# A change to a kernel

A Trainium2 kernel in Tile. Each change is traced through the code before it is run; then its result is given, and at the end why.

## The inputs

From the reference program:

~~~python
D_MODEL = 1024
BATCH = 1
SEQ = 1024
DEPTH = 2
GRID_W = 64
CTX_LEN = 256
N_EVEN = (DEPTH + 1) // 2
N_ODD = DEPTH // 2
EPS = 1e-6
ML_HEADS = 4
ML_DK = 64
ML_DV = 128
ML_CHUNK = 64
SC_WIDTH = D_MODEL // 2
CONV_K = 3
HYB_SIZES = (ML_HEADS * ML_DK, ML_HEADS * ML_DK, ML_HEADS * ML_DV, ML_HEADS * ML_DV, 4 * ML_HEADS, SC_WIDTH, SC_WIDTH, SC_WIDTH)
HYB_IN = sum(HYB_SIZES)
HYB_OUT = ML_HEADS * ML_DV + SC_WIDTH
ATT_HEADS = 16
KV_HEADS = 4
HEAD_DIM = 64
ATT_IN = (ATT_HEADS + 2 * KV_HEADS) * HEAD_DIM
Q_BLOCK = 128
ROPE_THETA = 10000.0
MLP_HIDDEN = 4 * D_MODEL
kernel_name = "hybrid_mlstm_conv_gqa_dit_trunk"
_drawn_inputs = setup_inputs
def setup_inputs(seed: int = 0) -> dict:
    key = jax.random.key(seed)
    ks = jax.random.split(key, 20)
    nrm = lambda k, shape, s: jax.random.normal(k, shape, jnp.float32) * s
    d = D_MODEL
    ig_b = nrm(ks[11], (N_EVEN, 2, ML_HEADS), 0.1)
    fg_b = jnp.linspace(3.0, 6.0, ML_HEADS, dtype=jnp.float32)[None, None, :] + nrm(ks[12], (N_EVEN, 2, ML_HEADS), 0.1)
    return {
        "x": nrm(ks[0], (BATCH, SEQ, d), 1.0),
        "c": nrm(ks[1], (BATCH, d), 1.0),
        "ctx": nrm(ks[2], (BATCH, CTX_LEN, d), 1.0),
        "c_ctx": nrm(ks[3], (d,), 1.0),
        "ada_w": nrm(ks[4], (DEPTH, d, 6 * d), d ** -0.5),
        "ada_b": nrm(ks[5], (DEPTH, 6 * d), 0.02),
        "norm1_g": 1.0 + nrm(ks[6], (DEPTH, d), 0.05),
        "norm2_g": 1.0 + nrm(ks[7], (DEPTH, d), 0.05),
        "mlp_w1": nrm(ks[8], (DEPTH, d, MLP_HIDDEN), d ** -0.5),
        "mlp_w2": nrm(ks[9], (DEPTH, MLP_HIDDEN, d), MLP_HIDDEN ** -0.5),
        "hyb_w_in": nrm(ks[10], (N_EVEN, d, HYB_IN), d ** -0.5),
        "hyb_gate_b": jnp.stack([ig_b, fg_b], axis=2).reshape(N_EVEN, 4 * ML_HEADS),
        "mlstm_norm_g": 1.0 + nrm(ks[13], (N_EVEN, ML_HEADS * ML_DV), 0.05),
        "conv_w": nrm(ks[14], (N_EVEN, CONV_K, SC_WIDTH), CONV_K ** -0.5),
        "hyb_w_out": nrm(ks[15], (N_EVEN, HYB_OUT, d), HYB_OUT ** -0.5),
        "att_w_in": nrm(ks[16], (N_ODD, d, ATT_IN), d ** -0.5),
        "q_norm_g": 1.0 + nrm(ks[17], (N_ODD, HEAD_DIM), 0.05),
        "k_norm_g": 1.0 + nrm(ks[18], (N_ODD, HEAD_DIM), 0.05),
        "att_w_out": nrm(ks[19], (N_ODD, ATT_HEADS * HEAD_DIM, d), (ATT_HEADS * HEAD_DIM) ** -0.5),
    }
def setup_inputs(seed=0):
    import zlib
    import numpy as np
    out = dict(_drawn_inputs(seed))
    spreads = {}
    factors = {'mlstm_norm_g': 6.503, 'q_norm_g': 8.0, 'k_norm_g': 8.0}
    for name, (base, spread) in spreads.items():
        noise = np.random.default_rng([zlib.crc32(name.encode()), seed]).standard_normal(out[name].shape)
        drawn = base * np.exp(spread * noise) if base else spread * noise
        out[name] = __import__('jax').numpy.asarray(drawn.astype(out[name].dtype))
    for name, factor in factors.items():
        out[name] = (out[name] * factor).astype(out[name].dtype)
    return out
~~~

## The kernel

This version passes the check below. Parts that the changes do not touch are left out, as marked.

~~~python
from contextlib import ExitStack
from functools import partial
import numpy as np
import concourse.bass as bass
import concourse.tile as tile
from concourse import mybir
from concourse.masks import make_identity
from concourse._compat import with_exitstack
F32 = mybir.dt.float32
F32R = mybir.dt.float32r
AF = mybir.ActivationFunctionType
ALU = mybir.AluOpType
AX = mybir.AxisListType
PSUM = bass.MemoryType.PSUM
DRAM = bass.MemoryType.DRAM
P = 128
D = 1024
SEQ = 1024
CTX = 256
KT = D // P
TBS = [(0, 512), (512, 512), (1024, 256)]
EPS = 1e-6
NEG = -1.0e30
HIDDEN = 4096
KEYS = SEQ + CTX
NTT = KEYS // P
def rope_tables():
    half = 32
# ... lines 29 to 38 left out
def trunk(ctx, tc, a, out):
    nc = tc.nc
    sp, act, dve, pool, pe = nc.sync, nc.scalar, nc.vector, nc.gpsimd, nc.tensor
    def opened(name, bufs=1, space=None, side=None):
        kw = {"space": space} if space is not None else {}
        if side is not None:
            kw["side"] = side
        return tc.tile_pool(name=name, bufs=bufs, reuse_waits="tile", **kw)
    const = ctx.enter_context(opened("const"))
    act_pool = ctx.enter_context(opened("act", 4))
    raw_pool = ctx.enter_context(opened("raw", 3))
    hl_pool = ctx.enter_context(opened("hl", 8))
    wctx = ExitStack()
    ctx.callback(wctx.close)
    hc_pool = wctx.enter_context(opened("hc", 2))
    dram = ctx.enter_context(opened("dram", 1, DRAM))
# ... lines 55 to 57 left out
    def psum():
        return ps_pool.tile([P, 512], F32, name="ps", tag="ps")
    ident = const.tile([P, P], F32, name="ident")
    make_identity(nc, ident)
    ones_f = const.tile([P, P], F32, name="ones_f")
# ... lines 63 to 71 left out
    def split(hi, lo, src, hi_eng=None, lo_eng=None):
        (hi_eng or act.copy)(out=hi, in_=src)
        (lo_eng or pool).tensor_tensor(out=lo, in0=src, in1=hi.bitcast(F32), op=ALU.subtract)
    def load_raw(src, shape):
        r = raw_pool.tile([P] + shape, F32, name="raw", tag="raw")
        sp.dma_start(out=r, in_=src)
        return r
    def load_split(src, shape, lo_eng=None, r=None):
        r = r or load_raw(src, shape)
        hi = hl_pool.tile([P] + shape, F32R, name="whi", tag="hl")
        lo = hl_pool.tile([P] + shape, F32R, name="wlo", tag="hl")
        split(hi, lo, r, lo_eng=lo_eng)
        return hi, lo
    def kt_view(w, c0, n):
        return w[:, c0:c0 + n].rearrange("(kt p) c -> p kt c", p=P)
# ... lines 87 to 91 left out
    sp.dma_start(out=rows1[0:8, :], in_=vec_rows(a["c"][0]))
    sp.dma_start(out=rows1[8:16, :], in_=vec_rows(a["c_ctx"]))
    sp.dma_start(out=rows1[16:64, :], in_=vec_rows(a["ada_b"][0]))
    sp.dma_start(out=rows1[64:72, :], in_=vec_rows(a["norm1_g"][0]))
    sp.dma_start(out=rows1[72:80, :], in_=vec_rows(a["norm1_g"][1]))
    sp.dma_start(out=rows1[80:88, :], in_=vec_rows(a["norm2_g"][0]))
    sp.dma_start(out=rows1[88:96, :], in_=vec_rows(a["norm2_g"][1]))
    sp.dma_start(out=rows1[96:108, :], in_=a["conv_w"][0].rearrange("k (r p) -> (k r) p", p=P))
    rows2 = pre_pool.tile([48, P], F32, name="rows2")
    sp.dma_start(out=rows2, in_=vec_rows(a["ada_b"][1]))
# ... lines 102 to 117 left out
    n1g = [cols[:, 48:56], cols[:, 56:64]]
    n2g = [cols[:, 64:72], cols[:, 72:80]]
    convw = cols[:, 80:92].rearrange("p (k i) -> p k i", k=3)
    pre.close()
    mod = [const.tile([P, 48, 2], F32, name=f"mod{l}") for l in range(2)]
    def ada_chunks(layer, chunks, tiles, rows_of):
        for ch in chunks:
# ... lines 125 to 139 left out
            dve.tensor_tensor(
                out=mod[layer][:, ch * 4:ch * 4 + 4, :],
                in0=tp[:, 0:8].rearrange("p (i w) -> p i w", w=2),
                in1=ada_bias[layer][:, ch * 4:ch * 4 + 4].unsqueeze(2).broadcast_to([P, 4, 2]),
                op=ALU.add,
            )
            yield
    bigs = [act_pool.tile([P, KT, 512], F32, name="ada", tag="act") for _ in range(4)]
    def quarters():
        big = bigs.pop(0)
        for q in range(4):
            yield big[:, q * 2:q * 2 + 2]
# ... lines 152 to 163 stand in the diff
                        accs.append(p.tile([P, 512], F32, name=f"aacc{w}", tag=f"aacc{w}"))
                    for k in range(2):
                        kt = q * 2 + k
                        c = cvec[:, kt, w:w + 1]
                        if kt == 0:
                            dve.tensor_scalar(out=accs[w], in0=r[:, k, :], scalar1=c, scalar2=None, op0=ALU.mult)
                        else:
                            dve.scalar_tensor_tensor(out=accs[w], in0=r[:, k, :], scalar=c, in1=accs[w], op0=ALU.mult, op1=ALU.add)
                yield
            for w in w_of(ch):
                tp = psum()
# ... lines 175 to 180 left out
    def step(it, n=1):
        for _ in range(n):
            if next(it, "end") == "end":
                return
    def norm_cols(layer, which, g):
        t = const.tile([P, 8, 2], F32, name=f"ng{layer}{which}")
        lo = 8 if which == 1 else 32
        n = 1 if (layer, which) == (1, 2) else 2
        dve.scalar_tensor_tensor(
            out=t[:, :, 0:n], in0=mod[layer][:, lo:lo + 8, 0:n], scalar=1.0,
            in1=g.unsqueeze(2).broadcast_to([P, 8, n]), op0=ALU.add, op1=ALU.mult)
        return t
    def new_xT(p, n=3):
        return [p.tile([P, KT, TBS[b][1]], F32, name=f"xT{b}") for b in range(n)]
    xs = ExitStack()
    x_pool = xs.enter_context(opened("x", 1, side="right"))
    xT = new_xT(x_pool)
    def load_x(tt, raw=False):
        src = a["x"][0][tt * P:(tt + 1) * P, :] if tt < 8 else a["ctx"][0][(tt - 8) * P:(tt - 7) * P, :]
        r = raw_pool.tile([P, D], F32, name="xr", tag="raw") if raw else hl_pool.tile([P, D], F32, name="xr", tag="hl")
        sp.dma_start(out=r, in_=src)
        b, off = tt // 4, (tt % 4) * P
        for half in range(2):
            tp = psum()
            for i in range(4):
                kt = half * 4 + i
                pe.transpose(tp[:, i * P:(i + 1) * P], r[:, kt * P:(kt + 1) * P], ident)
            eng = dve.tensor_copy if half else act.copy
            eng(out=xT[b][:, half * 4:half * 4 + 4, off:off + P], in_=tp.rearrange("p (i t) -> p i t", i=4))
    def new_h(b):
        n = TBS[b][1]
        if b < 2:
# ... lines 213 to 232 stand in the diff
        def stat(self):
            p, n = self.p, self.n
            ss = psum()
            pe.matmul(ss[:, 0:n], ones_r, self.hi, start=True, stop=False)
            pe.matmul(ss[:, 0:n], ones_r, self.lo, start=False, stop=True)
            self.rstd = self.keep([P, n], F32, name="rstd")
            act.activation(out=self.rstd, in_=ss[:, 0:n], func=AF.Ln, scale=1.0 / D, bias=eps_t)
            act.activation(out=self.rstd, in_=self.rstd, func=AF.Exp, scale=-0.5)
        def scaled(self, tiles):
            self.xn = [t[:, k, :] for t in tiles for k in range(4)]
            for kt, t in enumerate(self.xn):
                (dve if kt % 2 else pool).tensor_tensor(out=t, in0=self.xt[:, kt, :], in1=self.rstd, op=ALU.mult)
        def modulate(self, h):
            for kt in range(KT):
                hi, lo = h[0][:, kt, :], h[1][:, kt, :]
                ga, sh = self.g[:, kt, 0:1], self.shift[:, kt, 0:1]
                t = self.p.tile([P, self.n], F32, name="t", tag="t", bufs=2)
                if kt % 2:
                    dve.tensor_scalar(out=t, in0=self.xn[kt], scalar1=ga, scalar2=None, op0=ALU.mult)
                    act.activation(out=hi, in_=t, func=AF.Identity, bias=sh)
                    dve.scalar_tensor_tensor(out=lo, in0=t, scalar=sh, in1=hi.bitcast(F32), op0=ALU.add, op1=ALU.subtract)
                else:
                    act.activation(out=t, in_=self.xn[kt], func=AF.Identity, scale=ga, bias=sh)
                    split(hi, lo, t, lo_eng=dve)
        def apply(self):
# ... lines 258 to 264 stand in the diff
                    act.activation(out=hi[:, kt, :], in_=t, func=AF.Identity, bias=sh)
                    dve.scalar_tensor_tensor(out=lo[:, kt, :], in0=t, scalar=sh, in1=hi[:, kt, :].bitcast(F32), op0=ALU.add, op1=ALU.subtract)
                else:
                    pool.tensor_tensor(out=t, in0=self.xt[:, kt, :], in1=self.rstd, op=ALU.mult)
                    act.activation(out=t, in_=t, func=AF.Identity, scale=ga, bias=sh)
                    split(hi[:, kt, :], lo[:, kt, :], t, hi_eng=dve.tensor_copy if kt % 4 == 1 else None, lo_eng=dve)
            return hi, lo
    def mm3(ps, whi, wlo, hhi, hlo, start=True, stop=True, goes_on=False):
        pe.matmul(ps, whi, hhi, start=start, stop=False, skip_group_check=goes_on)
        pe.matmul(ps, whi, hlo, start=False, stop=False, skip_group_check=goes_on)
        pe.matmul(ps, wlo, hhi, start=False, stop=stop, skip_group_check=goes_on)
    def proj(ps, w, h, n):
        for kt in range(KT):
            mm3(ps[:, 0:n], w[0][:, kt, :], w[1][:, kt, :], h[0][:, kt, :], h[1][:, kt, :], kt == 0, kt == KT - 1)
    def add_gated(xT, b, m, ps, layer, gate):
        n, w = TBS[b][1], 0 if b < 2 else 1
        dve.scalar_tensor_tensor(
            out=xT[b][:, m, :], in0=ps[:, 0:n], scalar=mod[layer][:, gate * 8 + m, w:w + 1],
            in1=xT[b][:, m, :], op0=ALU.mult, op1=ALU.add)
# ... lines 284 to 286 left out
    nctx = ExitStack()
    np_ = nctx.enter_context(opened("nrm", 1, side="right"))
    s1 = mod[0][:, 0:8, :]
    norms = {}
    conv_w = lambda i: [load_split(kt_view(w_in, c0 + i * P, P), [KT, P], lo_eng=dve if i < 2 else None) for c0 in (2064, 2576, 1552)]
    def start(b, tts, keep=None):
        for tt in tts:
            load_x(tt, tt in (4, 5, 6))
        nb = Norm(np_, xT[b], b, None, s1, keep)
        norms[b] = nb
        for kt in range(KT):
            nb.square(kt, pool if b == 2 and kt % 2 == 0 else dve)
    def run_all(it):
        for _ in it:
# ... lines 301 to 307 left out
    norms[0].scaled([hc_pool.tile([P, 4, 512], F32, name="xn", tag="hc") for _ in range(2)])
    wc = conv_w(0)
    run_all(ada_chunks(0, (1, 3), quarters, np_rows))
    g1 = norms[0].g = norm_cols(0, 1, n1g[0])
# ... lines 312 to 358 left out
        norms[b].g = g1
        h[b] = norms[b].apply()
    def first(b, j):
        if (b, j) == (0, 0):
            normed(2)
            start(1, range(4, 8))
        if (b, j) == (2, 0):
            normed(1)
# ... lines 367 to 384 left out
    def park(b, layer):
        t = dram.tile([P, KT, TBS[b][1]], F32, name=f"park{layer}{b}")
        for q in range(4):
            sp.dma_start(out=t[:, 2 * q:2 * q + 2, :], in_=xT[b][:, 2 * q:2 * q + 2, :])
        return t
    def unpark(back, parked, b):
        for q in range(4):
            sp.dma_start(out=back[b][:, 2 * q:2 * q + 2, :], in_=parked[b][:, 2 * q:2 * q + 2, :])
    parked0 = [park(b, 0) for b in range(3)]
# ... lines 394 to 404 left out
    sp.dma_start(out=gbias, in_=a["hyb_gate_b"][0].unsqueeze(0).broadcast_to([P, 16]))
    mg = gt.tile([P, 512], F32, name="mg")
    sp.dma_start(out=mg, in_=a["mlstm_norm_g"][0].unsqueeze(0).broadcast_to([P, 512]))
    def tok_slice(tt):
        return tt // 4, (tt % 4) * P
    def load_cols(w, c0, n, lo_eng=None):
# ... lines 411 to 413 left out
        for kt in range(KT):
# ... lines 415 to 425 left out
    for half in (1, 0):
# ... lines 427 to 457 left out
        for f, src in ((0, ig_all), (1, fg_all)):
# ... lines 459 to 488 left out
        seq = gp([1, 2, 8, NTT], F32, name="seq")
# ... lines 490 to 534 left out
        sp.dma_start(out=u_d, in_=un)
        sp.dma_start(out=a_d, in_=av)
        yield
        gcp = psum()
        for k, src in enumerate((tg, wv, ev)):
# ... lines 540 to 543 left out
    for half in range(2):
# ... lines 545 to 578 left out
    mT.append(hc_pool.tile([P, 2, 4, 256], F32R, name="mT2", tag="hc"))
# ... lines 580 to 588 left out
        sp.dma_start(out=ub, in_=u_d[r0:r0 + 4, :].unsqueeze(0).broadcast_to([P, 4, P]))
# ... lines 590 to 601 left out
            kw = mw.tile([P, 4, 64], F32, name="kw", tag="kw", bufs=3)
# ... lines 603 to 609 left out
        first = tt not in kept
# ... lines 611 to 645 left out
    def outputs(d, step, ub, aq):
        tt = order[d][step]
        r0 = d * 64 + tt * 4
        first = step == 0
# ... lines 650 to 679 left out
        sp.dma_start(out=gso, in_=gso_d[tt].rearrange("p (h v) -> p h v", h=4))
        dve.tensor_tensor(out=ht, in0=ht, in1=hsum[tt], op=ALU.add)
        sq = mw.tile([P, P], F32, name="sqh", tag="sqh")
# ... lines 683 to 689 left out
    def turn(tt, ht):
# ... lines 691 to 695 left out
        hi, lo = mT[b][:, 0, :, off:off + P], mT[b][:, 1, :, off:off + P]
        split(hi, lo, tv, lo_eng=dve)
    def mlstm_out(b, m, py):
        n, ms = TBS[b][1], slice(m * P, (m + 1) * P)
        for i in range(4):
            mm3(py[:, 0:n], wm[i][0][:, ms], wm[i][1][:, ms], mT[b][:, 0, i, :], mT[b][:, 1, i, :], i == 0, i == 3)
# ... lines 702 to 704 left out
    sc, done, turned = {}, [], []
    nv = len(visits)
    BACK, FILL, NFILL, WHEN = 2, 19, 2, (1, 5)
    held = []
    for n in range(-3, nv + 3 + BACK):
# ... lines 710 to 720 left out
        if len(turned) > BACK or n > nv + 1 and turned:
            turn(*turned.pop(0))
        if done:
            r = done.pop(0)
            if r is not None:
                combine(*r)
                turned.append(r)
        if 0 <= n < nv:
            ub, _, aq, _ = sc.pop(n)
# ... lines 730 to 841 stand in the diff
            if p not in raws:
# ... lines 843 to 849 stand in the diff
                comb(s2, s1, a11, ALU.subtract)
                ss[p] = s1, s2
                v = s2
            elif i == 5:
                v = ss[p][0]
            elif i == 7:
                v = new()
                comb(v, a11, a21, ALU.subtract)
            elif i == 3:
                v = ss.pop(p)[1]
                comb(v, a12, v, ALU.subtract)
# ... lines 861 to 863 left out
        def products(p, i):
            if i in (1, 2, 5):
                bank = psum()
                if i == 1:
                    X[p] = bank
                elif i == 2:
                    Z[p] = bank
                else:
                    Z[p] = bank
# ... lines 873 to 885 stand in the diff
            act.activation(out=c, in_=c, func=AF.Square)
            return c
        def spill(p, i, t):
            sp.dma_start(out=hid_d[p // GROUP][i, :, p % GROUP, :], in_=t)
        def after(p, i):
# ... lines 891 to 897 stand in the diff
                us[p, 5] = copied(Z[p])
            elif i == 7:
                cs[p, 21] = squared(X[p], us.pop((p, 5)))
                spill(p, 2, cs[p, 21])
            elif i == 3:
                cs[p, 11] = squared(Z[p], us.pop((p, 6)))
                spill(p, 1, cs[p, 11])
            else:
# ... lines 906 to 912 stand in the diff
                comb(t2, b22, t1, ALU.subtract)
                spill(p, 6, t2)
                comb(b12, b22, b12, ALU.subtract)
                spill(p, 7, b12)
# ... lines 917 to 923 stand in the diff
        for n in range(LOOK):
            prep(*seq[n])
        late = []
        for n, (p, i) in enumerate(seq):
            if n + LOOK < len(seq):
                prep(*seq[n + LOOK])
            products(p, i)
            if n < len(early):
                late.append((p, i))
                if n + 1 == len(early):
                    begin()
                    for x in late:
                        after(*x)
            else:
# ... lines 938 to 944 stand in the diff
        new = lambda: sp_.tile([P, 512], F32, name="ssum", tag="ssum", bufs=10)
        def load(c):
            raws[c] = [act_pool.tile([P, GROUP, D], F32, name=f"w2{e}", tag="act") for e in "eo"]
            for q in range(GROUP):
                for e in range(2):
                    r0 = (2 * (c * GROUP + q) + e) * P
                    sp.dma_start(out=raws[c][e][:, q, :], in_=w2[r0:r0 + P, :])
        def prep(c, i, q):
# ... lines 953 to 977 left out
        X, Z = [None] * 4, [None] * 4
        GOES = {1: (0, 1), 2: (0, 1), 6: (0, 0), 5: (1, 0), 7: (1, 0), 3: (0, 0), 4: (1, 1)}
        def one(c, i, q, j):
            banks = X if i in (1, 6, 7, 4) else Z
            if q == 0 and FIRST[i]:
                banks[j] = psum()
            w, t, js = ws[c, i, q], ts[c, i, q], slice(j * P, (j + 1) * P)
            mm3(banks[j], w[:, 0, js], w[:, 1, js], t[:, 0], t[:, 1], FIRST[i] and q == 0, q == GROUP - 1, True)
# ... lines 986 to 991 stand in the diff
        for n, (c, i, q) in enumerate(items):
            if n + LOOK < len(items):
                prep(*items[n + LOOK])
            last = c == NPAIR // GROUP - 1
            if not (last and i == 4):
                for j in range(4):
                    one(c, i, q, j)
            elif q == GROUP - 1:
# ... lines 1000 to 1041 stand in the diff
        wv.extend(load_cols(a["att_w_in"][0], 1280, 256))
        for tt in (8, 9, 0, 1, 2, 3):
            pv = psum() if tt % 2 == 0 else pv
            half = pv[:, tt % 2 * 256:tt % 2 * 256 + 256]
            proj_tok(half, wv, h1, tt, 256)
            held.append((tt, half))
            if len(held) == LASTV:
                last()
        wk.extend(load_cols(a["att_w_in"][0], 1024, 256))
        for tt in (8, 9, 0, 1, 2, 3):
# ... lines 1052 to 1062 stand in the diff
    kst = [ap_.tile([P, 4, 2, TBS[b][1]], F32R, name=f"kst{b}") for b in range(3)]
    vst = ap_.tile([P, NTT * 4, 3, 64], F32R, name="vst")
    q_d = dram.tile([16, P, SEQ], F32, name="q_d")
    def score(k, qa_, nm, ps, pe, dve):
        i, qt, c = k // 12, k // 3 % 4, k % 3
        kv, n = i % 16 // 4, TBS[c][1]
        pe.matmul(ps[:, 0:n], qa_[:, qt * P:(qt + 1) * P], kst[c][:, kv, 0, :], start=True, stop=True)
        dve.tensor_reduce(out=nm[:, qt, c:c + 1], in_=ps[:, 0:n], axis=AX.X, op=ALU.max, negate=True)
    with opened("rope", 1, side="right") as rp:
        tab = hc_pool.tile([P, 2, 2, 8, 64], F32, name="tab", tag="hc")
        spill = hc_pool.tile([P, 4, 4, P], F32R, name="spill", tag="hc")
# ... lines 1074 to 1090 left out
        def heads(ps, tt, which):
            gq, rc, rs_ = gains[:, which], tab[:, which, 0], tab[:, which, 1]
            pv = ps[:, 0:256].rearrange("p (h d) -> p h d", h=4)
            if tt % 2:
                room = lambda i: rp.tile([P, 4, 64], F32, name="ef"[i], tag="ef"[i], bufs=2)
            else:
                room = lambda i: spill[:, 2 + i, tt // 2 % 2 * 2:tt // 2 % 2 * 2 + 2].rearrange("p a (b d) -> p (a b) d", b=2).bitcast(F32)
# ... lines 1098 to 1137 left out
        late = []
# ... lines 1139 to 1185 left out
        for keep in (2, 1, 0):
# ... lines 1187 to 1195 left out
        def __init__(self, engine):
            self.engine = engine
# ... lines 1198 to 1204 left out
    with opened("s", 3, PSUM) as scp, opened("st", 3, PSUM) as stp, opened("av", 2, PSUM) as avp, \
            opened("prob", 4, side="right") as bp, opened("sm", 4, side="right") as sm:
        blocks = [(b, hd) for b in range(2) for hd in range(16)]
        nb = len(blocks)
# ... lines 1209 to 1213 left out
            nms[i] = sm.tile([P, 4, 3], F32, name="nm", tag="nm")
# ... lines 1215 to 1234 left out
            pf = bp.tile([P, 512], F32, name="pf", tag="pf", bufs=PF)
            act_.activation(out=pf, in_=st, func=AF.Exp)
            pts[i, kt] = pf
        def part(i, kt):
            pf = pts[i, kt]
# ... lines 1240 to 1253 left out
        def finish(i):
            b, hd = blocks[i]
            if hd % 2 == 0:
                ofs[0] = ofs.get(0) or raw_pool.tile([P, 2, 512], F32, name="of", tag="raw")
            of, av = ofs[0], avs.pop(i)
            hs = slice((hd % 2) * 64, (hd % 2) * 64 + 64)
            act_.copy(out=of[hs, 0], in_=av[0:64])
            act_.activation(out=of[hs, 1], in_=av[64:128], func=AF.Ln)
            if hd % 2:
                act_.activation(out=of[:, 1], in_=of[:, 1], func=AF.Exp, scale=-1.0)
                outs.append((k + WAIT, i, of))
        def keep(i, of):
# ... lines 1266 to 1268 left out
        chunks = [(i, kt) for i in range(nb) for kt in range(NTT)]
# ... lines 1270 to 1272 left out
        PF, WAIT = 5, 3
        early = []
        qa[0], qa[1], nms[0] = ahead[:, 0], ahead[:, 1], nm0
        nms[1] = sm.tile([P, 4, 3], F32, name="nm", tag="nm")
# ... lines 1277 to 1306 left out
    at.close()
    ps_pool = ps_ctx.enter_context(opened("ps2", 8, PSUM))
    w_out = a["att_w_out"][0]
    lctx, rctx, x0ctx, x1ctx = ExitStack(), ExitStack(), ExitStack(), ExitStack()
    tbp = lctx.enter_context(opened("tb", 1))
    raw2 = lctx.enter_context(opened("raw2", 3))
    xT = [x1ctx.enter_context(opened("x1b", 1, side="right")).tile([P, KT, 512], F32, name="xT1")]
    np_ = rctx.enter_context(opened("nrm", 1, side="right"))
    xT.insert(0, x0ctx.enter_context(opened("x0b", 1, side="right")).tile([P, KT, 512], F32, name="xT0"))
    unpark(xT, parked1, 0)
    def att_out(b, m, py):
# ... lines 1318 to 1389 stand in the diff
    xT = new_xT(xctx.enter_context(opened("x3", 1)), 2)
    for b in (1, 0):
        unpark(xT, parked2, b)
    sp_ = sctx.enter_context(opened("fc2w", 1, side="right"))
    def put(b, kts=range(KT)):
        for tk in range(b * 4, b * 4 + 4):
            off = tok_slice(tk)[1]
            o = hl_pool.tile([P, 512], F32, name="part", tag="hl")
            tp = psum()
            for i in range(4):
                pe.transpose(tp[:, i * P:(i + 1) * P], xT[b][:, kts[i], off:off + P], ident)
# ... lines 1401 to 1409 stand in the diff
    fast_fc2(1, xT, sp_, hid_d, then)
    sctx.close()
    xctx.close()
    xs.close()
_INS = ['x', 'c', 'ctx', 'c_ctx', 'ada_w', 'ada_b', 'norm1_g', 'norm2_g', 'mlp_w1', 'mlp_w2', 'hyb_w_in', 'hyb_gate_b',
        'mlstm_norm_g', 'conv_w', 'hyb_w_out', 'att_w_in', 'q_norm_g', 'k_norm_g', 'att_w_out']
_OUTS = [((1, SEQ, D), "float32")]
def kernel(**inputs):
    import concourse.bacc as _bacc
# ... lines 1419 to 1421 left out
    arrays, args = {}, {}
    for name, v in [(n, inputs[n]) for n in _INS] + [("rope_c", cos), ("rope_s", sin)]:
        v = np.ascontiguousarray(v)
        arrays[f"in_{name}_dram"] = v
        args[name] = nc.dram_tensor(f"in_{name}_dram", v.shape, mybir.dt.from_np(v.dtype), kind="ExternalInput").ap()
# ... lines 1427 to 1432 left out
~~~

## The check

Each version is built for the chip and then run in the instruction-level simulator with its race detector on. The run must end, and the outputs must be finite and agree with the reference within bounds. A version can fail by a data race, a semaphore race, a deadlock, NaN or inf, wrong values, a read of memory that it has not written, or a refusal by the build. The simulator fills memory that was never written with NaN and refuses most reads of bytes that still belong to an earlier tile. Tile gives a tile its slot at its first write; tiles of one tag take their slots in the order in which the code first writes them, while other ready work may be reordered; a deadlock over slots is found when the kernel is built.

## Change 1, to the kernel above

~~~diff
--- before.py
+++ after.py
@@ -152,12 +152,12 @@
     def raws():
         while True:
             yield raw_pool.tile([P, 2, 512], F32, name="raw", tag="raw")
-    def ada_steps(p, layer, chunks, both):
+    def ada_steps(p, layer, chunks, both, raw_tile=None):
         w_of = lambda ch: (0, 1) if both(ch) else (0,)
         for ch in chunks:
             accs = []
             for q in range(4):
-                r = p.tile([P, 2, 512], F32, name="araw", tag="araw", bufs=2)
+                r = raw_tile() if raw_tile else p.tile([P, 2, 512], F32, name="araw", tag="araw", bufs=2)
                 sp.dma_start(out=r, in_=a["ada_w"][layer][q * 256:(q + 1) * 256, ch * 512:(ch + 1) * 512].rearrange("(kt p) c -> p kt c", p=P))
                 for w in w_of(ch):
                     if q == 0:
@@ -213,20 +213,22 @@
             return tuple(act_pool.tile([P, KT, n], F32R, name=f"h{b}{s}", tag="act") for s in "hl")
         return tuple(hc_pool.tile([P, KT, n], F32R, name=f"h{b}{s}", tag="hc") for s in "hl")
     class Norm:
-        def __init__(self, p, xt, b, g, shift, keep=None):
-            self.p, self.xt, self.b, self.g, self.shift = p, xt, b, g, shift
+        def __init__(self, p, xt, b, g, shift, keep=None, tbufs=2, room="acc"):
+            self.p, self.xt, self.b, self.g, self.shift, self.tbufs, self.done = p, xt, b, g, shift, tbufs, 0
+            self.room = room
             self.keep = keep or partial(p.tile, tag="rstd")
             self.n = TBS[b][1]
         def square(self, kt, add=dve):
             p, n = self.p, self.n
-            if kt == 0:
-                self.acc = p.tile([P, n], F32, name="acc", tag="acc")
+            self.done += 1
+            if self.done == 1:
+                self.acc = p.tile([P, n], F32, name="acc", tag=self.room)
                 act.activation(out=self.acc, in_=self.xt[:, kt, :], func=AF.Square)
             else:
                 sq = p.tile([P, n], F32, name="sq", tag="sq", bufs=2)
                 act.activation(out=sq, in_=self.xt[:, kt, :], func=AF.Square)
                 add.tensor_tensor(out=self.acc, in0=self.acc, in1=sq, op=ALU.add)
-            if kt == KT - 1:
+            if self.done == KT:
                 self.hi = p.tile([P, n], F32R, name="ahi", tag="ahi")
                 self.lo = p.tile([P, n], F32R, name="alo", tag="sq", bufs=2)
                 split(self.hi, self.lo, self.acc, hi_eng=dve.tensor_copy, lo_eng=dve)
@@ -258,7 +260,7 @@
             p, n, w = self.p, self.n, 0 if self.b < 2 else 1
             hi, lo = new_h(self.b)
             for kt in range(KT):
-                t = p.tile([P, n], F32, name="t", tag="t", bufs=2)
+                t = p.tile([P, n], F32, name="t", tag="t", bufs=self.tbufs)
                 ga, sh = self.g[:, kt, w:w + 1], self.shift[:, kt, w:w + 1]
                 if kt % 4 == 3:
                     dve.scalar_tensor_tensor(out=t, in0=self.xt[:, kt, :], scalar=ga, in1=self.rstd, op0=ALU.mult, op1=ALU.mult)
@@ -730,112 +732,23 @@
             done.append(outputs(*visits[n], ub, aq))
     assert not done and not turned
     ml.close()
-    x_pool = xs.enter_context(opened("x", 1, side="right"))
-    xT = new_xT(x_pool)
-    for b in range(3):
-        unpark(xT, parked0, b)
-    g2 = norm_cols(0, 2, n2g[0])
-    def project_out(p, bs, emit, xT, layer, g, h):
-        pend = None
-        for b in bs:
-            nb = Norm(p, xT[b], b, g, mod[layer][:, 24:32, :])
-            for m in range(KT):
-                py = held.pop(0) if held and b == 2 else psum()
-                if b < 2:
-                    emit(b, m, py)
-                add_gated(xT, b, m, py, layer, 2)
-                nb.square(m)
-                if m == WHEN[pend is not None and pend.b == 2] and pend is not None:
-                    pend.stat()
-                    h[pend.b] = pend.apply()
-            pend = nb
-        def finish():
-            pend.stat()
-            h[pend.b] = pend.apply()
-        return finish
-    def mlp(layer, h, xT, fp, head, last, first=lambda: None, extra=lambda: None, close=lambda: None, then=None, close_tail=lambda last: last(), done=lambda b: None):
-        w1, w2 = a["mlp_w1"][layer], a["mlp_w2"][layer]
-        nb, nm = len(h), HIDDEN // P
-        wa, wb, hid = {}, {}, {}
-        def fc1(m, b, quick=False):
-            n = TBS[b][1]
-            pf = psum()
-            proj(pf, wa[m], h[b], n)
-            s = fp.tile([P, n], F32, name="s", tag="s", bufs=2)
-            act.activation(out=s, in_=pf[:, 0:n], func=AF.Relu)
-            (dve if quick else pool).tensor_tensor(out=s, in0=s, in1=s, op=ALU.mult)
-            hid[m, b] = [fp.tile([P, n], F32R, name=f"s{x}", tag=f"s{x}", bufs=5) for x in "hl"]
-            split(*hid[m, b], s, lo_eng=dve)
-        def fc2(ms, b, then=lambda j: None):
-            n = TBS[b][1]
-            s_ = [hid.pop((m, b)) for m in ms]
-            for j in range(KT):
-                js = slice(j * P, (j + 1) * P)
-                py = psum()
-                for m, (shi, slo) in zip(ms, s_):
-                    mm3(py[:, 0:n], wb[m][0][:, js], wb[m][1][:, js], shi, slo, m == ms[0], m == ms[-1])
-                add_gated(xT, b, j, py, layer, 5)
-                then(j)
-        def get1(m, lo_eng=None):
-            wa[m] = load_split(kt_view(w1, m * P, P), [KT, P], lo_eng)
-        def get2(m, lo_eng=None):
-            wb[m] = load_split(w2[m * P:(m + 1) * P, :], [D], lo_eng)
-        get1(0)
-        get1(1)
-        get2(0, dve)
-        get2(1)
-        for b in head:
-            fc1(0, b, b == head[-1])
-            if b == head[0]:
-                first()
-            fc1(1, b, b == head[-1])
-            if b == head[-1]:
-                get1(2, dve)
-                fc1(2, head[0])
-            fc2((0, 1), b)
-        for m in range(2, nm - 1):
-            get2(m)
-            get1(m + 1)
-            for b in range(nb):
-                if (m, b) != (2, head[0]):
-                    fc1(m, b)
-                if m > 2:
-                    fc2((m - 1,), b)
-                if b < 2 or m % 8 == 3:
-                    extra()
-        get2(nm - 1)
-        close()
-        fc1(nm - 1, last[0], True)
-        for i, b in enumerate(last):
-            if i + 1 < nb:
-                fc1(nm - 1, last[i + 1], True)
-            after = then(b) if then else lambda j: None
-            def each(j):
-                after(j)
-                if j == 2 and i:
-                    done(last[i - 1])
-            fc2((nm - 2, nm - 1), b, each)
-        close_tail(partial(done, last[-1]))
     ORDER = (1, 2, 6, 5, 7, 3, 4)
     FIRST = {1: True, 2: True, 5: True, 6: False, 7: False, 3: False, 4: False}
     NPAIR = HIDDEN // P // 2
-    GROUP = 4
+    GROUP, CB, SB, UB = 4, 7, (3, 6), (3, 4)
     def comb(out, a_, b_, op, eng=None):
         (eng or dve).tensor_tensor(out=out, in0=a_, in1=b_, op=op)
     def hl_pair(src, n, lo_eng=None):
         w = hl_pool.tile([P, 2] + n, F32R, name="w", tag="hl")
         split(w[:, 0], w[:, 1], src, lo_eng=lo_eng or dve)
         return w
-    def fast_fc1(layer, tb, wp, raw_pools, hid_d, head, begin=lambda: None, extra=lambda: None):
+    def fast_fc1(layer, tb, wp, raw_tile, hid_d, head, begin=lambda: None, extra=lambda: None):
         w1 = a["mlp_w1"][layer]
         raws, ss, ws, X, Z, us, cs = {}, {}, {}, {}, {}, {}, {}
-        count = [0]
         def load(p):
             raws[p] = []
             for k in range(2):
-                rp = raw_pools[count[0] % len(raw_pools)]
-                count[0] += 1
-                r = rp.tile([P, 4, 256], F32, name="raw", tag="raw")
+                r = raw_tile([P, 4, 256])
                 sp.dma_start(out=r, in_=w1[k * 512:(k + 1) * 512, p * 256:(p + 1) * 256].rearrange("(kt p) c -> p kt c", p=P))
                 raws[p].append(r)
         def prep(p, i):
@@ -843,7 +756,7 @@
                 load(p)
             r0, r1 = raws[p]
             a11, a21, a12, a22 = r0[:, :, 0:P], r0[:, :, P:256], r1[:, :, 0:P], r1[:, :, P:256]
-            new = lambda: wp.tile([P, 4, P], F32, name="ssum", tag="ssum", bufs=4)
+            new = lambda: wp.tile([P, 4, P], F32, name="ssum", tag="ssum", bufs=SB[layer])
             if i == 6:
                 s1, s2 = new(), new()
                 comb(s1, a21, a22, ALU.add)
@@ -873,13 +786,13 @@
             bank = X[p] if i in (1, 6, 7, 4) else Z[p]
             w, t = ws.pop((p, i)), tb[i]
             for kt in range(4):
-                mm3(bank, w[:, 0, kt], w[:, 1, kt], t[:, 0, kt], t[:, 1, kt], FIRST[i] and kt == 0, kt == 3, True)
+                mm3(bank, w[:, 0, kt], w[:, 1, kt], t[0][:, kt], t[1][:, kt], FIRST[i] and kt == 0, kt == 3, True)
         def copied(bank):
-            u = wp.tile([P, 512], F32, name="u", tag="u", bufs=3)
+            u = wp.tile([P, 512], F32, name="u", tag="u", bufs=UB[layer])
             act.copy(out=u, in_=bank)
             return u
-        def squared(bank, add=None):
-            c = wp.tile([P, 512], F32, name="c", tag="c", bufs=9)
+        def squared(bank, add=None, early=False):
+            c = hl_pool.tile([P, 512], F32, name="c", tag="hl") if early else wp.tile([P, 512], F32, name="c", tag="c", bufs=CB)
             if add is not None:
                 comb(c, bank, add, ALU.add)
             act.activation(out=c, in_=bank if add is None else c, func=AF.Relu)
@@ -891,7 +804,7 @@
             if i == 1:
                 us[p, 1] = copied(X[p])
             elif i == 2:
-                cs[p, 12] = squared(Z[p], us.pop((p, 1)))
+                cs[p, 12] = squared(Z[p], us.pop((p, 1)), p < head)
             elif i == 6:
                 us[p, 6] = copied(X[p])
             elif i == 5:
@@ -906,7 +819,7 @@
                 b11, b12, b21 = (cs.pop((p, n)) for n in (11, 12, 21))
                 b22 = squared(X[p])
                 spill(p, 3, b22)
-                new = lambda: wp.tile([P, 512], F32, name="c", tag="c", bufs=9)
+                new = lambda: wp.tile([P, 512], F32, name="c", tag="c", bufs=CB)
                 t1, t2, t4 = new(), new(), new()
                 comb(t1, b12, b11, ALU.subtract)
                 spill(p, 5, t1)
@@ -917,7 +830,7 @@
                 comb(t4, b21, t2, ALU.subtract)
                 spill(p, 4, t4)
         early = [(p, i) for p in range(head) for i in (1, 2)]
-        seq = early + [(p, i) for p in range(head) for i in ORDER[2:]] + [(p, i) for p in range(head, NPAIR) for i in ORDER]
+        seq = early + [(p, 6) for p in range(head)] + [(p, i) for p in range(head) for i in ORDER[3:]] + [(p, i) for p in range(head, NPAIR) for i in ORDER]
         for p in range(head):
             load(p)
         LOOK = 3
@@ -938,7 +851,7 @@
                 after(p, i)
             if i == 4:
                 extra()
-    def fast_fc2(layer, xT, sp_, hid_d, then=lambda b, ks: None):
+    def fast_fc2(layer, xT, sp_, hid_d, then=lambda b, k: None):
         w2 = a["mlp_w2"][layer]
         raws, ss, ws, ts, fetched = {}, {}, {}, {}, {}
         items = [(c, i, q) for c in range(NPAIR // GROUP) for i in ORDER for q in range(GROUP)]
@@ -986,6 +899,8 @@
             if q == GROUP - 1:
                 half, b = GOES[i]
                 add_gated(xT, b, half * 4 + j, banks[j], layer, 5)
+                if c == NPAIR // GROUP - 1 and i in (2, 7, 3, 4):
+                    then(b, half * 4 + j)
         LOOK = 3
         for n in range(LOOK):
             prep(*items[n])
@@ -1000,42 +915,190 @@
                 for j in range(4):
                     for k in range(GROUP):
                         one(c, i, k, j)
-            if last and q == GROUP - 1:
-                if i == 2:
-                    then(1, range(0, 4))
-                elif i == 7:
-                    then(0, range(4, 8))
-                elif i == 3:
-                    then(0, range(0, 4))
-                elif i == 4:
-                    then(1, range(4, 8))
-    h = [None] * 3
-    fctx, nctx, actx = ExitStack(), ExitStack(), ExitStack()
-    fp = fctx.enter_context(opened("mlp", 1, side="right"))
+    class Blocks:
+        def __init__(self, p, g, shift):
+            self.p, self.g, self.shift, self.tb, self.n = p, g, shift, {}, 0
+        def temp(self, p=None):
+            self.n += 1
+            if p is not None and self.n % 3:
+                return p.tile([P, 512], F32, name="t", tag="t", bufs=8)
+            return self.p.tile([P, 512], F32, name="t", tag="t", bufs=4)
+        def scaled(self, nb, kt, p=None):
+            t = self.temp(p)
+            dve.scalar_tensor_tensor(out=t, in0=nb.xt[:, kt, :], scalar=self.g[:, kt, 0:1], in1=nb.rstd, op0=ALU.mult, op1=ALU.mult)
+            return t
+        def moved(self, t, kt):
+            act.activation(out=t, in_=t, func=AF.Identity, bias=self.shift[:, kt, 0:1])
+        def put(self, i, k, t):
+            split(self.tb[i][0][:, k], self.tb[i][1][:, k], t, lo_eng=dve)
+        def pair(self, i, new):
+            t = new([P, 2, 4, 512])
+            self.tb[i] = t[:, 0], t[:, 1]
+        def first(self, nb, new):
+            for i in (1, 2):
+                self.pair(i, new)
+                for k in range(4):
+                    kt = (i - 1) * 4 + k
+                    t = self.scaled(nb, kt)
+                    self.moved(t, kt)
+                    self.put(i, k, t)
+        def second(self, nb, new, new2, room=None):
+            f = lambda ap: ap.bitcast(F32)
+            hi, lo = (f(x) for x in self.tb[1])
+            for i in (6, 5):
+                self.pair(i, new)
+            for i in (7, 3):
+                self.pair(i, new2)
+            late = []
+            def rest(k, t22, t2, t3):
+                comb(t2, t22, t2, ALU.subtract)
+                self.put(5, k, t2)
+                self.put(7, k, t3)
+                self.put(3, k, t22)
+            for k in range(4):
+                t12, t22 = self.scaled(nb, k, room), self.scaled(nb, k + 4, room)
+                self.moved(t12, k)
+                self.moved(t22, k + 4)
+                t3, t2 = t12, self.temp(room)
+                comb(t3, t22, t12, ALU.subtract)
+                comb(t2, t3, hi[:, k], ALU.add)
+                comb(t2, t2, lo[:, k], ALU.add)
+                self.put(6, k, t2)
+                late.append((k, t22, t2, t3))
+                if room is None:
+                    rest(*late.pop())
+            for x in late:
+                rest(*x)
+        def last(self, hi4, lo4, temp):
+            self.tb[4] = hi4, lo4
+            f = lambda ap: ap.bitcast(F32)
+            for k in range(4):
+                t, u = temp(), temp()
+                for o, x in ((t, 0), (u, 1)):
+                    comb(o, f(self.tb[2][x][:, k]), f(self.tb[6][x][:, k]), ALU.subtract)
+                comb(t, t, u, ALU.add)
+                self.put(4, k, t)
+    act_big = lambda shape: act_pool.tile(shape, F32R, name="tb", tag="act")
+    class Later:
+        def tile(self, *args, **kw):
+            return self.p.tile(*args, **kw)
+    class Raws:
+        def __init__(self, pools):
+            self.pools, self.n = pools, 0
+        def __call__(self, shape):
+            self.n += 1
+            return self.pools[self.n % len(self.pools)].tile(shape, F32, name="raw", tag="raw")
+    def x_of(ctx_, b):
+        return ctx_.enter_context(opened(f"x{b}", 1, side="right")).tile([P, KT, TBS[b][1]], F32, name=f"xT{b}")
+    x2ctx, x1ctx, nctx, x0ctx, lctx, actx = (ExitStack() for _ in range(6))
+    g2 = norm_cols(0, 2, n2g[0])
+    shift = mod[0][:, 24:32, :]
+    x2 = x_of(x2ctx, 2)
+    x1 = x_of(x1ctx, 1)
     np_ = nctx.enter_context(opened("nrm", 1, side="right"))
-    fin = project_out(np_, (2, 0, 1), mlstm_out, xT, 0, g2, h)
-    g1 = g2 = ada1 = None
-    norms, h1, parked1 = [None] * 3, [None] * 3, {}
-    def first0():
-        nonlocal ada1
-        fin()
-        nctx.close()
-        ada1 = ada_steps(actx.enter_context(opened("adp", 1, side="right")), 1, range(12), lambda ch: ch < 4)
-    def close0():
-        nonlocal np_, g1, g2
-        step(ada1, 1000)
-        actx.close()
-        g1 = norm_cols(1, 1, n1g[1])
-        g2 = norm_cols(1, 2, n2g[1])
-        np_ = nctx.enter_context(opened("nrm", 1, side="right"))
-    def then0(b):
-        norms[b] = Norm(np_, xT[b], b, g1, mod[1][:, 0:8, :])
-        return norms[b].square
+    xT = [x_of(x0ctx, 0), x1, x2]
+    for b in (2, 0, 1):
+        unpark(xT, parked0, b)
+    nbs = [Norm(np_, xT[b], b, g2, shift, tbufs=4) for b in range(3)]
+    blocks = Blocks(np_, g2, shift)
+    parked2 = {}
+    for b in (2, 0, 1):
+        for m in range(KT):
+            py = held.pop(0) if b == 2 else psum()
+            if b < 2:
+                mlstm_out(b, m, py)
+            add_gated(xT, b, m, py, 0, 2)
+            nbs[b].square(m)
+            if (b, m) == (0, 5):
+                nbs[2].stat()
+                h2 = nbs[2].apply()
+            if (b, m) == (1, 1):
+                nbs[0].stat()
+                blocks.first(nbs[0], act_big)
+                parked2[0] = park(0, 2)
+    nbs[1].stat()
+    x0ctx.close()
+    tbp = lctx.enter_context(opened("tb", 1))
+    blocks.second(nbs[1], act_big, lambda shape: tbp.tile(shape, F32R, name="tb", tag="tb", bufs=2))
+    parked2[1] = park(1, 2)
+    nctx.close()
+    x1ctx.close()
+    raw2 = lctx.enter_context(opened("raw2", 2))
+    raw_tile = Raws((raw_pool, raw2, raw_pool, raw2, raw_pool))
+    ada1 = ada_steps(actx.enter_context(opened("adp", 1, side="right")), 1, range(12), lambda ch: ch < 4, lambda: raw_tile([P, 2, 512]))
+    def ctx_mlp(layer, h, fp, extra):
+        w1, w2 = a["mlp_w1"][layer], a["mlp_w2"][layer]
+        n, nm = CTX, HIDDEN // P
+        wa, wb, hid = {}, {}, {}
+        zero = fp.tile([P, P], F32R, name="zero")
+        act.activation(out=zero, in_=ones_f, func=AF.Copy, scale=0.0)
+        sums = [psum() for _ in range(4)]
+        def get(w, src, shape):
+            r = raw_tile([P] + shape)
+            sp.dma_start(out=r, in_=src)
+            return load_split(None, shape, pool, r)
+        def get1(m):
+            wa[m] = get(w1, kt_view(w1, m * P, P), [KT, P])
+        def get2(m):
+            wb[m] = get(w2, w2[m * P:(m + 1) * P, :], [D])
+        def fc1(m):
+            pf = psum()
+            proj(pf, wa.pop(m), h, n)
+            s = fp.tile([P, n], F32, name="s", tag="s", bufs=2)
+            act.activation(out=s, in_=pf[:, 0:n], func=AF.Relu)
+            act.activation(out=s, in_=s, func=AF.Square)
+            hid[m] = [fp.tile([P, n], F32R, name=f"s{x}", tag=f"s{x}", bufs=4) for x in "hl"]
+            split(*hid[m], s, lo_eng=dve)
+        def fc2(m):
+            shi, slo = hid.pop(m)
+            w = wb.pop(m)
+            for j in range(KT):
+                js = slice(j * P, (j + 1) * P)
+                mm3(sums[j // 2][:, j % 2 * n:(j % 2 + 1) * n], w[0][:, js], w[1][:, js], shi, slo, False, m == nm - 1, True)
+        get1(0)
+        get1(1)
+        for s in sums:
+            pe.matmul(s, zero, h[0][:, 0:2, :].rearrange("p k t -> p (k t)"), start=True, stop=True)
+        for m in range(nm):
+            fc1(m)
+            get2(m)
+            if m:
+                fc2(m - 1)
+            if m + 2 < nm:
+                get1(m + 2)
+            extra(m)
+        fc2(nm - 1)
+        for j in range(KT):
+            add_gated(xT, 2, j, sums[j // 2][:, j % 2 * n:(j % 2 + 1) * n], layer, 5)
+    with opened("ctx", 1, side="right") as fp:
+        ctx_mlp(0, h2, fp, lambda m: step(ada1) if m < 20 else None)
+    hid_d = [dram.tile([8, P, GROUP, 512], F32, name=f"hid0{c}") for c in range(NPAIR // GROUP)]
+    wp = actx.enter_context(opened("fc1w", 1, side="right"))
+    blocks.last(*(hc_pool.tile([P, 4, 512], F32R, name="tb4", tag="hc") for _ in range(2)),
+                lambda: wp.tile([P, 512], F32, name="c", tag="c", bufs=CB))
+    fast_fc1(0, blocks.tb, wp, raw_tile, hid_d, 0, extra=lambda: step(ada1, 3))
+    step(ada1, 1000)
+    actx.close()
+    lctx.close()
+    g1 = norm_cols(1, 1, n1g[1])
+    g2 = norm_cols(1, 2, n2g[1])
+    x3ctx, sctx = ExitStack(), ExitStack()
+    xT = new_xT(x3ctx.enter_context(opened("x3", 1)), 2) + [x2]
+    for b in (1, 0):
+        unpark(xT, parked2, b)
+    sp_ = sctx.enter_context(opened("fc2w", 1, side="right"))
+    np_ = nctx.enter_context(opened("nrm", 1, side="right"))
+    norms = [Norm(np_, xT[b], b, g1, mod[1][:, 0:8, :], room="acc1" if b == 1 else "acc") for b in range(3)]
+    h1, parked1 = [None] * 3, {}
     def done0(b):
         norms[b].stat()
         h1[b] = norms[b].apply()
         if b < 2:
             parked1[b] = park(b, 1)
+    def then0(b, k):
+        norms[b].square(k)
+        if norms[b].done == KT and b == 0:
+            done0(0)
     wv, wk, held, held_k = [], [], [], {}
     LASTV = 3
     def first_values(last):
@@ -1052,11 +1115,16 @@
             pk = psum() if tt % 2 == 0 else pk
             held_k[tt] = pk[:, tt % 2 * 256:tt % 2 * 256 + 256]
             proj_tok(held_k[tt], wk, h1, tt, 256)
-    mlp(0, h, xT, fp, (0, 2, 1), (2, 0, 1), first0, lambda: step(ada1), close0, then0, first_values, done0)
+    for k in range(KT):
+        norms[2].square(k)
+    done0(2)
+    fast_fc2(0, xT, sp_, hid_d, then0)
+    first_values(partial(done0, 1))
     h = h1
     nctx.close()
-    fctx.close()
-    xs.close()
+    sctx.close()
+    x2ctx.close()
+    x3ctx.close()
     w_in = a["att_w_in"][0]
     at = ExitStack()
     ap_ = at.enter_context(opened("att", 1, side="right"))
@@ -1318,72 +1386,34 @@
         if (b, m) == (0, 4):
             unpark(xT, parked1, 1)
         proj(py, load_split(kt_view(w_out, m * P, P), [KT, P], dve if early else None, early.pop(0) if early else None), o_t[b], 512)
-    tb = {}
     shift = mod[1][:, 24:32, :]
-    def normed_of(nb, kt, t):
-        pool.tensor_tensor(out=t, in0=nb.xt[:, kt, :], in1=nb.rstd, op=ALU.mult)
-        act.activation(out=t, in_=t, func=AF.Identity, scale=g2[:, kt, 0:1], bias=shift[:, kt, 0:1])
-    def temp():
-        return np_.tile([P, 512], F32, name="t", tag="t", bufs=4)
-    def tokens0(nb):
-        for i in (1, 2):
-            tb[i] = act_pool.tile([P, 2, 4, 512], F32R, name=f"tb{i}", tag="act")
-            for k in range(4):
-                t = temp()
-                normed_of(nb, (i - 1) * 4 + k, t)
-                split(tb[i][:, 0, k], tb[i][:, 1, k], t, lo_eng=dve)
-    def tokens1(nb):
-        for i in (6, 5):
-            tb[i] = act_pool.tile([P, 2, 4, 512], F32R, name=f"tb{i}", tag="act")
-        for i in (7, 3):
-            tb[i] = tbp.tile([P, 2, 4, 512], F32R, name=f"tb{i}")
-        f = lambda ap: ap.bitcast(F32)
-        for k in range(4):
-            t12, t22, t1 = temp(), temp(), temp()
-            normed_of(nb, k, t12)
-            normed_of(nb, k + 4, t22)
-            comb(t1, t12, f(tb[1][:, 0, k]), ALU.subtract)
-            comb(t1, t1, f(tb[1][:, 1, k]), ALU.subtract)
-            comb(t12, t22, t12, ALU.subtract)
-            t2 = temp()
-            comb(t2, t22, t1, ALU.subtract)
-            for i, t in ((6, t2), (5, t1), (7, t12), (3, t22)):
-                split(tb[i][:, 0, k], tb[i][:, 1, k], t, lo_eng=dve)
-    def tokens4(p4, wp):
-        tb[4] = p4.tile([P, 2, 4, 512], F32R, name="tb4")
-        f = lambda ap: ap.bitcast(F32)
-        for k in range(4):
-            t, u = (wp.tile([P, 512], F32, name="c", tag="c", bufs=9) for _ in range(2))
-            comb(t, f(tb[2][:, 0, k]), f(tb[6][:, 0, k]), ALU.subtract)
-            comb(u, f(tb[2][:, 1, k]), f(tb[6][:, 1, k]), ALU.subtract)
-            comb(t, t, u, ALU.add)
-            split(tb[4][:, 0, k], tb[4][:, 1, k], t, lo_eng=dve)
     nbs = [Norm(np_, xT[b], b, g2, shift) for b in range(2)]
+    blocks = Blocks(np_, g2, shift)
+    parked2 = {}
     for b in range(2):
         for m in range(KT):
             py = psum()
             att_out(b, m, py)
             add_gated(xT, b, m, py, 1, 2)
             nbs[b].square(m)
-            if (b, m) == (1, 3):
+            if (b, m) == (1, 1):
                 nbs[0].stat()
-                tokens0(nbs[0])
-                parked2 = {0: park(0, 2)}
+                blocks.first(nbs[0], act_big)
+                parked2[0] = park(0, 3)
     hid_d = [dram.tile([8, P, GROUP, 512], F32, name=f"hid1{c}") for c in range(NPAIR // GROUP)]
-    actx = ExitStack()
-    class Later:
-        def tile(self, *args, **kw):
-            return self.p.tile(*args, **kw)
-    wp = Later()
     nbs[1].stat()
-    tokens1(nbs[1])
-    parked2[1] = park(1, 2)
     x0ctx.close()
+    with opened("room", 1, side="right") as room:
+        blocks.second(nbs[1], act_big, lambda shape: tbp.tile(shape, F32R, name="tb", tag="tb", bufs=2), room)
+    parked2[1] = park(1, 3)
     rctx.close()
     x1ctx.close()
+    actx = ExitStack()
     p4 = actx.enter_context(opened("tb4p", 1, side="right"))
-    wp.p = actx.enter_context(opened("fc1w", 1, side="right"))
-    fast_fc1(1, tb, wp, [raw_pool, raw2], hid_d, 3, begin=lambda: tokens4(p4, wp))
+    wp = actx.enter_context(opened("fc1w", 1, side="right"))
+    t4 = p4.tile([P, 2, 4, 512], F32R, name="tb4")
+    fast_fc1(1, blocks.tb, wp, Raws((raw_pool, raw2)), hid_d, 3,
+             begin=lambda: blocks.last(t4[:, 0], t4[:, 1], lambda: wp.tile([P, 512], F32, name="c", tag="c", bufs=CB)))
     actx.close()
     lctx.close()
     xctx, sctx = ExitStack(), ExitStack()
@@ -1401,9 +1431,10 @@
             (dve.tensor_copy if tk % 2 else act.copy)(out=o, in_=tp)
             sp.dma_start(out=out[0, tk * P:(tk + 1) * P, kts[0] * P:kts[0] * P + 512], in_=o)
     waiting = []
-    def then(b, ks):
-        waiting.append((b, ks))
-        if (b, ks[0]) in ((0, 0), (1, 4)):
+    def then(b, k):
+        if k % 4 == 3:
+            waiting.append((b, range(k - 3, k + 1)))
+        if (b, k) in ((0, 3), (1, 7)):
             for x in waiting:
                 put(*x)
             waiting.clear()
~~~

### Trace

1. Hunks in order:
 - `ada_steps` gains `raw_tile`.
 - `Norm` gains `tbufs`, `room` and a counter `done`.
 - `project_out` and `mlp` go. `CB=7`, `SB=(3,6)`, `UB=(3,4)` size tags `c`, `ssum`, `u`.
 - `fast_fc1` takes `raw_tile` and indexes `t[0][:, kt]`. Early `c` tiles move to tag `hl`, and `seq` runs product 6 of all head pairs first.
 - `fast_fc2` calls `then(b, k)` per row.
 - `Blocks`, `Raws` and `ctx_mlp` (four held PSUM banks) are new, and layer 0 is rebuilt on them.
 - Layer 1 uses `Blocks` with a `room` pool, and the final `then` adapts.

2. Right-side pools of layer 0. Opened: x2, x1, nrm, x0. `x0ctx.close()`, `nctx.close()`, `x1ctx.close()` leave x2, so the order is last in, first out. Then adp; ctx opened and closed; fc1w; `actx.close()` drops fc1w, adp. Then fc2w, nrm, closed nrm, fc2w, x2. Left: tb, raw2 closed together, then x3. Layer 1: x1b, nrm, x0b; x0b closed, `room` opened and closed, nrm, x1b closed. All nest.

3. Does the new algebra match? With t11 in `tb[1]`, `second` forms t3 = t22-t12 and t2 = t3+hi+lo = t22-t12+t11 (6). `rest` turns t2 into t22-t2 = t12-t11 (5), and puts t3 (7) and t22 (3). The removed code had t1 = t12-t11, t22-t12 and t22-t1: the same four. `last` gives tb2-tb6 from both parts, as before. `put(6, k, t2)` is traced before t2 is overwritten, so that order is tracked.

4. `temp` slots. `first` calls it 8 times, so n = 8. In `second` with a room, k=0 has n = 9 (nrm), 10 and 11 (room); k=3 has 18, 19, 20. `late` keeps 12 tiles: 4 in nrm (`bufs=4`) and 8 in room (`bufs=8`). Exactly enough. Without a room, `rest(*late.pop())` runs each trip, so three of four slots are live.

5. Norm tags in the projection loop. The nrm `t` tag is asked for with 4 by both `tbufs=4` and `Blocks.temp`. `acc`, `ahi`, `rstd` have one slot each. nb2 writes `ahi` at (2,7) and `stat` reads it at (0,5); nb0 writes at (0,7), read at (1,1); nb1 after that. nb2's `alo` holds one `sq` slot until (0,5), leaving one for squares, whose adds release it. These indices equal the 5 and 1 that the removed `project_out` took from `WHEN`.

6. Act slots (4). `blocks.first` takes two, `act_big` for 6 and 5 two more, the same number the removed h0 and h1 took. 7 and 3 use tb (2 slots). After `fast_fc1` they are dead, and `fast_fc2` loads chunks of two. At `done0(0)` in the last chunk, chunk 3 holds two and `new_h(0)` takes the two of chunk 2. `new_h(1)` comes after the last product. hc: h2, then tb4 once `ctx_mlp` is traced, then h1[2] once `fast_fc1` is.

7. `ctx_mlp` accumulation: does `start=False` throughout add onto stale PSUM? Each bank first gets `pe.matmul(s, zero, h[0][:, 0:2, :]...)` with `start=True`, 128 x 512: zero times finite h2. The Trainium skill's PSUM page says such a matmul clears the bank's bits, overwrites and sets the bits of the columns written. All 512 columns become 0 with bits set, so the two 256-column sums of a bank both add correctly with no later start. `zero` is written by ScalarE as F32R from `ones_f`; the matmuls carry `skip_group_check`. `add_gated` reads after m = 31.

8. PSUM counts. The ctx phase holds four banks plus a transient `pf` and ada bank. The pool's size is on a left-out line. `fast_fc2` holds X and Z, eight banks. When `then0` reaches `done0(0)` at i=3, j=3, all Z banks have been read by `add_gated`, so `stat` can take one while X waits for i=4. The pool needs eight, as `ps2` has; the declaration is unseen.

9. hl slots (8). ctx: wa1, wb0, wa2 at m=0 are six tiles; m=1 has wb0, wa2, wb1, then wa3 after `fc2(0)`: six. Layer 1 `fast_fc1`: four w pairs in flight plus three early `c`: seven. Layer 0 has head 0, so no early ones.

10. `c`, `u`, `ssum`. Layer 0 at i=4: b11, b12, b21, b22, t1, t2, t4 = 7 = `CB`. Layer 1 head pairs have b12 in hl, six. `u` in layer 1: three `us[p, 6]` plus one `us[p, 5]` = 4 = `UB[1]`; layer 0 never exceeds two. `ssum`: three pairs of s1, s2 = 6; does i=7's `new()` need a seventh? s1 of p=0 is last read by prep(0,5), which precedes prep(0,7), so six suffice. Layer 0: s1, s2, then the i=7 tile, 3.

11. Raw slots. The five-entry list in `Raws` sends three of five to raw_pool (3 slots) and two to raw2 (2). A pair's two tiles are last read by prep(p,7) and prep(p,4), both traced before `load(p+1)`. Ada tiles are consumed before the generator yields. With raws[p+1] live, each pool keeps at least one slot, so no release lies later than its need. Layer 1: 3 head pairs need 6 of 3+3.

12. `then` timing. GOES: b1 half 0 ends with i=2, b0 half 1 with 7, b0 half 0 with 3, b1 half 1 with 4, matching the listed `(2, 7, 3, 4)`. norms[0] squares k=4..7 then 0..3; `self.done == 1` opens acc and `== KT` closes it, so the order is harmless. norms[1] starts at i=2 and stays open over norms[0]; the separate `acc1` tag avoids waiting for it. For output, `k % 4 == 3` appends the same three ranges before (0,3), and (1,4..7) at (1,7).

13. DRAM: park names 20, 21, 30, 31 are distinct from 00 to 11. `parked2[0]` is stored after all b=0 adds and `parked2[1]` after b=1's; `unpark` reads both into x3. x2 stays in SBUF until norms[2]. `parked1[b]` reads the rebound `xT`.

14. Space, above the pools that stay. In `blocks.second`: x2 8 + x1 16 + nrm 18 + tb 32 = 74 KiB, against 78 in the removed x 40 + mlp 24 + nrm 14. In layer 0 `fc1w`: 8 + 32 + 8 + adp accumulators 4 + (6+6+14) = 78, plus any unseen adp tile. Layer 1 `fc1w`: 32 + 12 + 16 + 12 + 8 + 14 = 94, equal to the passing layer 1 peak of tb 32 + raw2 12 + x1 16 + nrm 18 + x0 16. `fast_fc2` in layer 0 has unseen tiles, so that total cannot be formed.

15. Weighing: values, slots, stack order and bits close. The riskiest new access is the never-started accumulation into `sums`, closed by the `start=True` zero matmul over all 512 columns. What remains is the unseen part of the space totals, and slot counts that match exactly. The forecast is a pass.

Verdict before the run: it passes the check (chance of passing: 83 in 100).

### Result

The version passed the check.

## Why change 1 passed

A near version deadlocked:

~~~text
DeadlockException: Deadlock detected!
Tile tab_14102 (needed by I-14106, InstDMACopy from kernel.py::1145) is waiting for a slot of tag 'hc' of pool 'hc' (bufs=2); all of that tag's slots are held by h2h_11133, h2l_11134.
Tile acc_13473 (needed by I-13474, InstActivation from kernel.py::225) is waiting for a slot of tag 'acc' (without tag= or offset=, a tile's tag is its name) of pool 'nrm' (bufs=1); all of that tag's slots are held by acc_13203.
Tile sq_13493 (needed by I-13494, InstActivation from kernel.py::228) is waiting for a slot of tag 'sq' (without tag= or offset=, a tile's tag is its name) of pool 'nrm' (bufs=2); all of that tag's slots are held by sq_13479, sq_13486.
[cut]
~~~

From that version to this one:

~~~diff
--- before.py
+++ after.py
@@ -214,6 +214,7 @@
         return tuple(hc_pool.tile([P, KT, n], F32R, name=f"h{b}{s}", tag="hc") for s in "hl")
     class Norm:
-        def __init__(self, p, xt, b, g, shift, keep=None, tbufs=2):
+        def __init__(self, p, xt, b, g, shift, keep=None, tbufs=2, room="acc"):
             self.p, self.xt, self.b, self.g, self.shift, self.tbufs, self.done = p, xt, b, g, shift, tbufs, 0
+            self.room = room
             self.keep = keep or partial(p.tile, tag="rstd")
             self.n = TBS[b][1]
@@ -222,5 +223,5 @@
             self.done += 1
             if self.done == 1:
-                self.acc = p.tile([P, n], F32, name="acc", tag="acc")
+                self.acc = p.tile([P, n], F32, name="acc", tag=self.room)
                 act.activation(out=self.acc, in_=self.xt[:, kt, :], func=AF.Square)
             else:
@@ -1088,5 +1089,5 @@
     sp_ = sctx.enter_context(opened("fc2w", 1, side="right"))
     np_ = nctx.enter_context(opened("nrm", 1, side="right"))
-    norms = [Norm(np_, xT[b], b, g1, mod[1][:, 0:8, :]) for b in range(3)]
+    norms = [Norm(np_, xT[b], b, g1, mod[1][:, 0:8, :], room="acc1" if b == 1 else "acc") for b in range(3)]
     h1, parked1 = [None] * 3, {}
     def done0(b):
~~~

The weak place is the order in which `fast_fc2` finishes blocks in its last chunk. `ORDER` and `GOES` give block 1 rows 0 to 3 at i=2, block 0 rows 4 to 7 at 7 and rows 0 to 3 at 3, then block 1 rows 4 to 7 at 4. So `norms[1]` writes its `acc` first and needs it until the `split` after its eighth square, while `norms[0]` runs wholly inside that span.

`room="acc1" if b == 1 else "acc"` keeps the two sums in separate slots. The near version used `tag="acc"` with one slot for both. Its message says that `acc_13473` waits while `acc_13203` holds the tag; by the order above these are likely the tiles of `norms[0]` and `norms[1]`. `sq_13479` and `sq_13486` hold both `sq` slots and are likely squares of `norms[0]` that cannot be added without its `acc`. The later squares of `norms[1]`, which must be added before `acc_13203` can be released, come behind them in tag `sq`: a cycle. The `tab` line shows a later `hc` request stuck behind it.

The rule comes from the check's slot order and the message: a one-slot tag cannot serve two tiles when the first is released only by work queued behind the second. The build found it, so the near version gives no program for a chip.

The trace in hindsight. The forecast was right. Step 12 decided it: it derived the order of finished rows, saw that `norms[1]` "stays open over norms[0]", and named `acc1` as the protection. It spoke of waiting where sharing would have been a deadlock through `sq`. The recounts hold: 4 + 8 temporaries, 7 `c` tiles, 4 `u`, 6 `ssum`, and 74, 78, 78 and 94 KiB. Step 8 rested on the unseen size of the PSUM pool and step 14 on unseen `fast_fc2` tiles; the pass settles that both fit in the build. Step 15 ranked the zero-started `sums` above the `acc` tag, though the near run failed on the tag.

To carry over. When a change finishes blocks in interleaved order, check every one-slot tag they share: if one block's accumulator stays open while another's opens and closes, and the first is released only by work queued behind the second, each needs its own slot, and the shared temporaries behind them must be followed too.
